# A change to a kernel

A Trainium2 kernel in Tile. Each change is traced through the code before it is run; then its result is given, and at the end why.

## The inputs

From the reference program:

~~~python
D_MODEL = 1024
BATCH = 1
SEQ = 1024
DEPTH = 2
HEAD_DIM = 64
N_HEADS = D_MODEL // HEAD_DIM
D_FF = 4 * D_MODEL
DECAY_LORA = 64
AAA_LORA = 64
GATE_LORA = 160
N_SHIFT_MIX = 6
BLOCK_Q = 128
N_A_LAYERS = DEPTH // 2
N_B_LAYERS = DEPTH - N_A_LAYERS
NORM_EPS = 1e-6
GN_EPS = 64e-5
kernel_name = "rwkv7_fox_yoco_hybrid"
_drawn_inputs = setup_inputs
def setup_inputs(seed: int = 0) -> dict:
    key = jax.random.key(seed)
    ks = iter(jax.random.split(key, 40))
    D, H, N, F = D_MODEL, N_HEADS, HEAD_DIM, D_FF
    nA, nB = N_A_LAYERS, N_B_LAYERS
    nrm = lambda shape, s: s * jax.random.normal(next(ks), shape, jnp.float32)
    gain = lambda shape: 1.0 + nrm(shape, 0.05)
    decay_base = jnp.linspace(-6.5, -1.5, D, dtype=jnp.float32)
    inp = {}
    inp["x"] = jax.random.normal(next(ks), (BATCH, SEQ, D), jnp.float32)
    inp["rwkv_norm_g"] = gain((nA, D))
    inp["rwkv_mu"] = jax.random.uniform(next(ks), (nA, N_SHIFT_MIX, D), jnp.float32)
    inp["rwkv_w_rkv"] = nrm((nA, 3, D, D), D ** -0.5)
    inp["rwkv_w0"] = decay_base[None] + nrm((nA, D), 0.1)
    inp["rwkv_w1"] = nrm((nA, D, DECAY_LORA), D ** -0.5)
    inp["rwkv_w2"] = nrm((nA, DECAY_LORA, D), 0.1 * DECAY_LORA ** -0.5)
    inp["rwkv_a0"] = nrm((nA, D), 0.1)
    inp["rwkv_a1"] = nrm((nA, D, AAA_LORA), D ** -0.5)
    inp["rwkv_a2"] = nrm((nA, AAA_LORA, D), 0.1 * AAA_LORA ** -0.5)
    inp["rwkv_g1"] = nrm((nA, D, GATE_LORA), D ** -0.5)
    inp["rwkv_g2"] = nrm((nA, GATE_LORA, D), GATE_LORA ** -0.5)
    inp["rwkv_k_k"] = 0.85 + nrm((nA, D), 0.05)
    inp["rwkv_k_a"] = 1.0 + nrm((nA, D), 0.05)
    inp["rwkv_r_k"] = nrm((nA, H, N), 0.1)
    inp["rwkv_lnx_w"] = gain((nA, D))
    inp["rwkv_lnx_b"] = nrm((nA, D), 0.02)
    inp["rwkv_w_o"] = nrm((nA, D, D), 0.5 * D ** -0.5)
    inp["kv_norm_g"] = gain((D,))
    inp["kv_w"] = nrm((D, 2 * D + H), D ** -0.5)
    inp["kv_f_bias"] = jax.random.uniform(next(ks), (H,), jnp.float32, 0.5, 3.0)
    inp["k_norm_g"] = gain((H, N))
    inp["attn_norm_g"] = gain((nB, D))
    inp["attn_w_q"] = nrm((nB, D, D), D ** -0.5)
    inp["q_norm_g"] = gain((nB, H, N))
    inp["attn_w_o"] = nrm((nB, D, D), 0.5 * D ** -0.5)
    inp["mlp_norm_g"] = gain((DEPTH, D))
    inp["mlp_w_in"] = nrm((DEPTH, D, F), D ** -0.5)
    inp["mlp_w_out"] = nrm((DEPTH, F, D), 0.5 * F ** -0.5)
    return inp
def setup_inputs(seed=0):
    import zlib
    import numpy as np
    out = dict(_drawn_inputs(seed))
    spreads = {}
    factors = {'rwkv_w1': 8.0,
     'rwkv_w2': 8.0,
     'rwkv_a0': 4.564,
     'rwkv_a1': 4.69,
     'rwkv_a2': 4.699,
     'rwkv_k_k': 4.335,
     'rwkv_k_a': 3.537,
     'rwkv_lnx_w': 4.108,
     'rwkv_lnx_b': 8.0,
     'kv_norm_g': 4.897,
     'k_norm_g': 8.0,
     'attn_norm_g': 8.0,
     'q_norm_g': 8.0}
    for name, (base, spread) in spreads.items():
        noise = np.random.default_rng([zlib.crc32(name.encode()), seed]).standard_normal(out[name].shape)
        drawn = base * np.exp(spread * noise) if base else spread * noise
        out[name] = __import__('jax').numpy.asarray(drawn.astype(out[name].dtype))
    for name, factor in factors.items():
        out[name] = (out[name] * factor).astype(out[name].dtype)
    return out
~~~

## The kernel

This version passes the check below. Parts that the changes do not touch are left out, as marked.

~~~python
import math
from contextlib import ExitStack, nullcontext
import concourse.bass as bass
import concourse.tile as tile
from concourse import mybir
from concourse.masks import make_identity
F32 = mybir.dt.float32
F32R = mybir.dt.float32r
AF = mybir.ActivationFunctionType
ALU = mybir.AluOpType
AX = mybir.AxisListType
PSUM = bass.MemoryType.PSUM
DRAM = bass.MemoryType.DRAM
P = 128
T = 1024
D = 1024
H = 16
N = 64
NK = D // P
C = 64
NCH = T // C
HC = NCH // 2
# ... lines 23 to 32 left out
HALF = [slice(0, 64), slice(64, 128)]
ENG = {
    "m0": {"n0": "spss", "n1": "vvvvvvvv", "r": "vsvssvssssssssss", "Bh": "ssssssss", "Bl": "ppppvpvv", "t1":
        "vvvv", "t2": "vvvv", "t3": "vvvv", "t4": "vpvp", "T1h": "psps", "T1l": "vpvp", "T2h": "ssss", "T2l": "vvvv",
        "T3h": "svsv", "T3l": "vpvp", "T4h": "ssss", "T4l": "ppvv", "B22h": "ssvs", "B22l": "vpvp", "wh":
        "sssvsssssvssss", "wl": "pppppvppvpppvv", "wf": "vvvvvvvp"},
    "m1": {"n0": "vvvv", "n1": "vvvvvvvv", "r": "vssvssssssssssss", "Bh": "pvspssss", "Bl": "vpvvvppv", "t1":
        "vpvv", "t2": "vvvv", "t3": "pvpv", "t4": "pvvv", "T1h": "ssss", "T1l": "pppp", "T2h": "ssss", "T2l": "vvvv",
        "T3h": "vvss", "T3l": "vvvv", "T4h": "ssss", "T4l": "vpvv", "B22h": "sssp", "B22l": "pvpp", "wh":
        "ssssssssvvvvvp", "wl": "pppvpvvpvvvvpv", "wf": "ppppvvvv"},
    "q": {"n0": "vvvv", "n1": "vvsvvvvv", "r": "ssssssssssssssss", "Bh": "vvvvvvvv", "Bl": "vpvpvpvp", "t1": "ppvv",
        "t2": "vvvv", "t3": "vpvv", "t4": "vvvv", "T1h": "ssss", "T1l": "pppp", "T2h": "ssss", "T2l": "vpvv", "T3h":
        "spvv", "T3l": "vpvp", "T4h": "ssss", "T4l": "vpvp", "B22h": "vsss", "B22l": "vvpp", "wh": "spspsssssssvss",
        "wl": "vpvpvpvvvvpvpv", "wf": "pvvvvpvv", "wg": "ssssssssssssssss"},
}
class K:
    pass
def engine(k, e):
    return {"v": k.nc.vector, "s": k.nc.scalar, "p": k.nc.gpsimd}[e]
def copy_on(k, e, out, x):
    (k.nc.scalar.copy if e == "s" else engine(k, e).tensor_copy)(out, x)
def scale_on(k, e, out, x, col):
    if e == "s":
# ... lines 56 to 72 stand in the diff
    k.ident = cp.tile([P, P], F32, name="ident")
    make_identity(nc, k.ident)
# ... lines 75 to 81 stand in the diff
    vec = lambda ap: ap.rearrange("(c p) -> c p", p=P)
    heads = lambda ap: ap.rearrange("h (e f) -> (h e f)", f=1)
    groups = [[("rwkv_norm_g", vec(a["rwkv_norm_g"][0])),
               ([f"mu{j}" for j in range(6)], a["rwkv_mu"][0].rearrange("j (c p) -> (j c) p", p=P))],
              [("a0", vec(a["rwkv_a0"][0])), ("k_k", vec(a["rwkv_k_k"][0])),
               ("k_a", vec(a["rwkv_k_a"][0])), ("r_k", vec(heads(a["rwkv_r_k"][0]))),
               ("kv_norm_g", vec(a["kv_norm_g"])), ("attn_norm_g", vec(a["attn_norm_g"][0])),
               ("k_norm_g", vec(heads(a["k_norm_g"]))), ("q_norm_g", vec(heads(a["q_norm_g"][0]))),
               ("mlp_norm_g0", vec(a["mlp_norm_g"][0])), ("mlp_norm_g1", vec(a["mlp_norm_g"][1]))]]
    for g, group in list(enumerate(groups))[which:which + 1]:
        rows = pool.tile([P, P], F32, tag="rows", name="rows")
        names = []
        for name, ap in group:
            new = name if isinstance(name, list) else [name]
# ... lines 96 to 114 stand in the diff
    nc.gpsimd.dma_start(k.f_bias, a["kv_f_bias"].rearrange("(h o) -> h o", o=1))
    def derive(name, src, mul, add):
        t = k.const.tile([P, NK], F32, name="c_" + name)
        nc.vector.tensor_scalar(t, k.col[src], mul, add, op0=ALU.mult, op1=ALU.add)
        k.col[name] = t
    derive("k_a1", "k_a", -0.5, 1.0)
    derive("k_ah", "k_a", 0.5, 0.0)
    derive("k_kh", "k_k", 0.5, 0.0)
    derive("a0h", "a0", 0.5, 0.0)
    derive("q_norm_g8", "q_norm_g", 0.125, 0.0)
def rwkv_keep(k):
    cp, dr = k.const, k.dram
# ... lines 127 to 129 left out
    k.d_vb = dr.tile([T, D], F32, name="d_vb")
# ... lines 131 to 136 left out
def prep_pools(k, prep, a, lp):
# ... lines 138 to 156 left out
def head_sums(k, xs):
    sums = k.psB.tile([P, HC, 2], F32, tag="psB", name="sums")
    for c in range(HC):
        k.nc.tensor.matmul(sums[:, c], flat(xs[c // 4][:, 2 * (c % 4):2 * (c % 4) + 2]), k.heads, start=True, stop=True)
    return sums
def beside(copy, dst, sums):
    for h, hs in enumerate(HALF):
        for c in range(2):
            copy(dst[hs, c::2], sums[HALF[c], :, h])
def prep_unit(k, p, hf, pool, kt, lora):
    nc, w = k.nc, k.pw
    cc = slice(HC * hf, HC * hf + HC)
    col = {n: a[:, p:p + 1] for n, a in k.col.items()}
# ... lines 170 to 172 left out
    a = lora_a(k, lora, p, hf)
    kt = kt[:, 512 * hf:512 * hf + 512].rearrange("p (c t) -> p c t", t=C)
    L = k.psA.tile(H3, F32, tag="psA", name="L")
# ... lines 176 to 179 left out
    nc.scalar.activation(E[:, :, 1:C + 1], L, AF.Exp, scale=-0.5 * EXPH)
    Em = tl("Em")
    nc.scalar.activation(Em, L, AF.Exp, scale=0.5 * EXPH)
# ... lines 183 to 187 left out
    nc.scalar.activation(sq, kt, AF.Square, scale=col["k_k"])
    nc.vector.scalar_tensor_tensor(KK, kt, col["k_k"], E[:, :, 0:C], op0=ALU.mult, op1=ALU.mult)
    nc.sync.dma_start(k.d_KR[cc, :, p, 0].rearrange("c q t -> q c t"), KK)
    nc.vector.tensor_tensor(Em, kt, Em, op=ALU.mult)
    nc.vector.tensor_scalar(BK[:, :, 0, :], a, 1.0, col["k_kh"], op0=ALU.add, op1=ALU.mult)
    nc.vector.tensor_tensor(BK[:, :, 0, :], Em, BK[:, :, 0, :], op=ALU.mult)
    nc.scalar.activation(a, a, AF.Identity, scale=col["k_ah"], bias=col["k_a1"])
    nc.vector.tensor_tensor(BK[:, :, 1, :], Em, a, op=ALU.mult)
# ... lines 196 to 199 left out
def prep_pair(k, p, units):
# ... lines 201 to 204 left out
    np_ = [k.psA.tile([P, HC, C], F32, tag="psA", name="np_") for _ in HALF]
    for c in range(NCH):
        for h, hs in enumerate(HALF):
            _, KK, BK = units[c // HC]
# ... lines 209 to 220 left out
def prep_receptance(k, p, hf, pool):
# ... lines 222 to 228 left out
    kt = pool.tile([P, HC, C], F32, tag=v, name="kr", bufs=n)
# ... lines 230 to 241 left out
def prep_inverse(k, b):
# ... lines 243 to 245 left out
    ones = Tb.rearrange("p g t m -> p g (t m)")
    nc.gpsimd.memset(ones, 0.0)
    nc.gpsimd.memset(ones[:, :, 0:1024:33], 1.0)
    for j in range(31):
        n, m = 31 - j, j + 1
        S = [P, 2, n, m]
# ... lines 252 to 259 left out
def rec_pools(k, ctx, a):
    nc, tc = k.nc, k.tc
    k.rc = ctx.enter_context(tc.tile_pool(name="rc", bufs=1, reuse_waits="tile"))
    k.rw = ctx.enter_context(tc.tile_pool(name="rw", bufs=2, reuse_waits="tile"))
    k.rw1 = ctx.enter_context(tc.tile_pool(name="rw1", bufs=1, reuse_waits="tile"))
    k.rzz = ctx.enter_context(tc.tile_pool(name="rzz", bufs=2, reuse_waits="tile"))
# ... lines 266 to 268 left out
    k.psA = ctx.enter_context(tc.tile_pool(name="rpA", bufs=3, space=PSUM, reuse_waits="tile"))
# ... lines 270 to 279 left out
    for half in range(2):
# ... lines 281 to 292 left out
    def matmul(self, *args, **kw):
        return self.tc.keep_in_program_order(self.tc.nc.tensor.matmul(*args, **kw))
    def transpose(self, *args):
        return self.tc.keep_in_program_order(self.tc.nc.tensor.transpose(*args))
# ... lines 297 to 334 left out
    aps = [k.psA.tile([P, 4, 2, C], F32, tag="psA", name="ap") for _ in HALF]
# ... lines 336 to 340 left out
def rec_turn(k, s, p4):
    tp = k.psA.tile([P, 4, P], F32, tag="psA", name="tp")
# ... lines 343 to 349 left out
    op = k.psA.tile([P, NK // 2, 32], F32, tag="psA", name="op")
# ... lines 351 to 360 left out
    op2 = k.psA.tile([P, NK // 2, 32], F32, tag="psA", name="op2")
# ... lines 362 to 429 left out
    nc.vector.tensor_tensor(Y, Y, rs.unsqueeze(2).broadcast_to(S3), op=ALU.mult)
# ... lines 431 to 438 left out
    zp = k.psA.tile([P, NK, C], F32, tag="psA", name="zp")
# ... lines 440 to 445 left out
def stage_recurrence(k, a, tile_of, gates):
    nc, tc = k.nc, k.tc
    with ExitStack() as ctx:
# ... lines 449 to 471 left out
        ss = k.rc.tile([P, NK], F32, name="ssx")
        def squares():
            while late:
                tt, zl = late.pop(0)
                tc.keep_in_program_order(nc.scalar.activation(zl.rearrange("p a b -> p (a b)"), xt[tt], AF.Square,
                                                              accum_out=ss[:, tt:tt + 1]))
# ... lines 478 to 500 left out
        def gate(s):
            c = s["c"]
            if c % 2 == 0:
                zs.append([k.rzz.tile([P, NK, P], F32R, tag=t, name=t) for t in ("zh", "zl")])
# ... lines 505 to 586 left out
        raw = first_half(k, xt, k.col["mlp_norm_g0"], "spss", "vsvssvss", k.rz, lambda i: [hn[i]],
                         lambda: k.psA.tile([P, 512], F32, tag="psA", name="tp"))
        def last_row(junk, pool):
            ss = pool.tile([P, 1], F32, name="ss")
# ... lines 591 to 598 left out
def split(k, pool, src, shape, hi_eng, lo_eng, tag="", dst=None):
# ... lines 600 to 609 left out
    lo_eng.tensor_tensor(lo, src, hi.bitcast(F32), op=ALU.subtract)
    return hi, lo
def load_w(k, ap, shape, q=None, hi_eng=None, lo_eng=None, gain=None):
    nc = k.nc
    raw = k.wp.tile([P, 1024], F32, tag="raw", name="raw", bufs=k.rawb)
    n = 1
    for d in shape[1:]:
        n *= d
    part = shape[0]
    def view(t):
        v = t[:part, :n]
        return v.rearrange("p (a b) -> p a b", b=shape[2]) if len(shape) == 3 else v
    (q or nc.sync).dma_start(view(raw), ap)
    hi = k.wp.tile([P, 1024], F32R, tag="whi", name="whi")
    lo = k.wp.tile([P, 1024], F32R, tag="wlo", name="wlo")
    if gain is not None:
        for j in range(shape[1]):
            nc.scalar.mul(view(hi)[:, j], view(raw)[:, j], gain[:, j:j + 1])
            nc.vector.scalar_tensor_tensor(view(lo)[:, j], view(raw)[:, j], gain[:, j:j + 1],
                                           view(hi)[:, j].bitcast(F32), op0=ALU.mult, op1=ALU.subtract)
# ... lines 630 to 638 left out
def row_squares(k, x, junk, ss):
    with k.tc.high_priority(offset=PRIO):
        k.nc.scalar.activation(junk, x, AF.Square, accum_out=ss)
def rows_rstd(k, pool, ss, rstd):
    with k.tc.high_priority(offset=PRIO):
        k.nc.vector.tensor_tensor(ss[:, 0], ss[:, 0], ss[:, 1], op=ALU.add)
        rsqrt_small(k, pool, rstd, ss[:, 0], 1.0 / D, 1e-6, tag="r")
def norm_T(k, ps_tile, xt, emit, tile_of, eng, half):
    hts = []
    for i in range(4 * half, 4 * half + 4):
        h = tile_of(i)
        with nullcontext() if half else k.tc.high_priority(offset=PRIO):
            for j, t in enumerate(h):
                n = D // len(h)
                scale_on(k, eng[i % 4], t, xt[i][:, j * n:j * n + n], k.rstd[i])
        hts.append(h)
    for kt in range(NK):
        tp = ps_tile()
        for j, h in enumerate(hts):
            h, c = h[kt * len(h) // NK], kt % (NK // len(h)) * P
            k.pe.transpose(tp[:, j * P:j * P + P], h[:, c:c + P], k.ident)
        emit(kt, half, tp)
def cols_of(pair, s):
    return pair[0][..., s], pair[1][..., s]
def proj_pairs(k, ps, xs, w, emit, lo_eng):
    nc = k.nc
    wv = w.rearrange("(k p) e -> p k e", p=P)
    G = w.shape[1] // 256
# ... lines 667 to 669 left out
    for g in range(G):
        pcs, nxt = nxt, pieces(g + 1) if g + 1 < G else None
        o = [[ps.tile([P, 512], F32, tag="mm", name="mm") for _ in range(2)] for _ in range(2)]
        for i, e in [(i, e) for i in range(NK) for e in range(2)] if g in (0, G - 1) else \
                [(i, e) for e in range(2) for i in range(NK)]:
            hi, lo = pcs[i // 4]
            es = slice(e * P, e * P + P)
            for wt, part in ((hi, 0), (hi, 1), (lo, 0)):
                for half in range(2):
                    nc.tensor.matmul(o[e][half], wt[:, i % 4, es], xs[i][part][:, 512 * half:512 * half + 512],
                                     start=i == 0 and wt is hi and part == 0, stop=i == NK - 1 and wt is lo)
            if i == NK - 1:
                emit(2 * g + e, o[e])
def proj_tokens(k, bank, xs, w, emit, lo_eng):
    wv = w.rearrange("(k p) e -> p k e", p=P)
    G, B = w.shape[1] // 256, T // 256
    for g in range(G):
        pcs = [load_w(k, wv[:, 4 * q:4 * q + 4, 256 * g:256 * g + 256], [P, 4, 256], lo_eng=lo_eng) for q in range(2)]
        os_ = [bank().rearrange("p (j e) -> p j e", j=2) for _ in range(B)]
        for i, b in [(i, b) for i in range(NK) for b in range(B)] if g in (0, G - 1) else \
                [(i, b) for b in range(B) for i in range(NK)]:
            o, (xh, xl), (wh, wl) = os_[b], xs[i], (t[:, i % 4] for t in pcs[i // 4])
            for j in range(2):
                ts = slice((2 * b + j) * P, (2 * b + j + 1) * P)
                for n, (x, y) in enumerate(((xh, wh), (xh, wl), (xl, wh))):
                    k.nc.tensor.matmul(o[:, j], x[:, ts], y, start=j == 0 and i == 0 and n == 0,
# ... lines 696 to 731 stand in the diff
    with ExitStack() as ctx, ExitStack() as prep:
        hp = ctx.enter_context(tc.tile_pool(name="a_h", bufs=1, reuse_waits="tile"))
        hT = [hp.tile([P, T + 1], F32, name=f"hT{i}") for i in range(NK)]
        k.wp = ctx.enter_context(tc.tile_pool(name="a_w", bufs=3, reuse_waits="tile"))
        k.rawb = 2
        mp = ctx.enter_context(tc.tile_pool(name="a_mix", bufs=8, reuse_waits="tile"))
        tp_ = ctx.enter_context(tc.tile_pool(name="a_t", bufs=2, reuse_waits="tile"))
        ps = ctx.enter_context(tc.tile_pool(name="a_ps", bufs=4, space=PSUM, reuse_waits="tile"))
# ... lines 740 to 747 stand in the diff
            with tc.high_priority(offset=PRIO):
                for i in range(NK):
                    t = tp_.tile([P, T], F32, tag="t", name="t")
                    nc.scalar.mul(t, hT[i][:, 1:T + 1], mu1[:, i:i + 1])
                    nc.vector.scalar_tensor_tensor(t, hT[i][:, 0:T], mu[:, i:i + 1], t, op0=ALU.mult, op1=ALU.add)
# ... lines 753 to 759 stand in the diff
        def tick():
            if live:
                with tc.high_priority(offset=PRIO):
                    prep_pair(k, *live.pop(0))
        def emit_k(e, o):
            kt = tp_.tile([P, T], F32, tag="o", name="kt", bufs=3)
            for hf in range(2):
                nc.scalar.copy(kt[:, 512 * hf:512 * hf + 512], o[hf])
            if e % 2 == 0:
                lora_w(k, lora, e // 2)
            units = []
            for hf in range(2):
                units.append(prep_unit(k, e, hf, tp_, kt, lora))
                tick()
            live.append((e, units))
        proj_pairs(k, ps, xk, wr[1], emit_k, nc.vector)
# ... lines 776 to 781 left out
        with tc.high_priority(offset=GP):
            loads = [prep_receptance(k, 0, hf, tp_) for hf in range(2)]
        def emit_r(e, o):
            with tc.high_priority(offset=PRIO):
                kr = []
                for hf in range(2):
                    kr.append(receptance(k, e, hf, o[hf], *loads.pop(0)))
                    if e + 1 < NK:
                        loads.append(prep_receptance(k, e + 1, hf, tp_))
                nc.scalar.copy(k.bon[:, :, 2 * e:2 * e + 2], head_sums(k, kr))
            if e == 1:
                prep_inverse(k, 0)
        proj_pairs(k, ps, xr, wr[0], emit_r, nc.vector)
        prep_inverse(k, 1)
        xv = mix(3)
        lnb = k.pi.tile([P, D], F32, name="lnb")
        nc.sync.dma_start(lnb, a["rwkv_lnx_b"].broadcast_to([P, D]))
        def emit_v(g, b, o):
            tv = tp_.tile([P, 2, 256], F32, tag="v", name="tv", bufs=3)
            nc.scalar.copy(tv, o)
# ... lines 802 to 806 left out
            else:
                nc.vector.tensor_tensor(vb, tv.rearrange("p j (h v) -> p j h v", v=N),
                                        k.bon[:, 2 * b:2 * b + 2, 4 * g:4 * g + 4].unsqueeze(3).broadcast_to([P, 2, 4, N]),
                                        op=ALU.mult)
            vb = vb.rearrange("p j h v -> p j (h v)")
            nc.vector.tensor_tensor(vb, vb, lnb[:, 256 * g:256 * g + 256].unsqueeze(1).broadcast_to([P, 2, 256]), op=ALU.add)
            nc.sync.dma_start(k.d_vb[256 * b:256 * b + 256, 256 * g:256 * g + 256].rearrange("(j t) e -> t j e", t=P), vb)
            nc.scalar.dma_start(k.d_v[256 * b:256 * b + 256, 256 * g:256 * g + 256].rearrange("(j t) e -> t j e", t=P), tv)
        turn = iter(range(P))
        def bank():
            pool, tag = (k.psA, "psA") if next(turn) % 7 < 3 else (ps, "mm")
            return pool.tile([P, 512], F32, tag=tag, name="mm")
        proj_tokens(k, bank, xv, wr[2], emit_v, nc.vector)
        prep.close()
        tile_of = right()
        with tc.high_priority(offset=GP):
            weights = gate_weights(k, a, tile_of)
        xg = mix(5)
        k.wo_early = ExitStack()
        k.woe = k.wo_early.enter_context(tc.tile_pool(name="r_we", bufs=1, side="right", reuse_waits="tile"))
# ... lines 827 to 864 stand in the diff
        nc.sync.dma_start(raw[64 * q:64 * q + 64], a["rwkv_w2"][0])
    bias = tp_.tile([P, D], F32, tag="o", name="l_rb", bufs=3)
    nc.gpsimd.memset(bias[64:128], 0.0)
    for q in (64, 96):
        nc.sync.dma_start(bias[q:q + 1], a["rwkv_w0"])
    nc.vector.tensor_copy(wh, raw)
    nc.vector.tensor_tensor(wl[0:64], raw[0:64], wh[0:64].bitcast(F32), op=ALU.subtract)
    nc.vector.tensor_copy(wl[64:128], bias[64:128])
    nc.vector.tensor_tensor(wl[96:97], bias[96:97], wl[64:65].bitcast(F32), op=ALU.subtract)
    raw = tp_.tile([P, D], F32, tag="o", name="l_ra", bufs=3)
    for q in range(2):
        nc.sync.dma_start(raw[64 * q:64 * q + 64], a["rwkv_a2"][0])
    ah, al = (lp.tile([P, D], F32R, name=f"la{n}") for n in "hl")
    split(k, None, raw, None, nc.vector, nc.vector, dst=(ah, al))
    return (ZW, ZB, wh, wl), (ZA, ah, al)
def lora_w(k, lora, g):
    nc = k.nc
    ZW, ZB, wh, wl = lora[0]
    fs = slice(256 * g, 256 * g + 256)
    k.th = []
    for b in range(4):
        o = k.psA.tile([P, 2, 256], F32, tag="psA", name="lw_ps")
        for j in range(2):
            ts = slice(P * (2 * b + j), P * (2 * b + j) + P)
            nc.tensor.matmul(o[:, j], ZW[:, ts], wh[:, fs], start=j == 0, stop=False)
            nc.tensor.matmul(o[:, j], ZB[:, ts], wl[:, fs], start=False, stop=j == 1)
        t = k.pw.tile([P, 2, 256], F32, tag=f"th{b}", name=f"th{b}")
        nc.scalar.activation(t, o, AF.Tanh, scale=0.5)
        nc.scalar.add(t, t, 1.0)
        k.th.append(t)
def lora_a(k, lora, p, hf):
    nc = k.nc
    ZA, ah, al = lora[1]
    fs, s = slice(p * P, p * P + P), slice(512 * hf, 512 * hf + 512)
    o = k.psA.tile([P, 512], F32, tag="psA", name="la_ps")
    nc.tensor.matmul(o, ah[:, fs], ZA[:, s], start=True, stop=False)
    nc.tensor.matmul(o, al[:, fs], ZA[:, s], start=False, stop=True)
    t = k.pw.tile([P, HC, C], F32, tag="a", name="a", bufs=2)
    nc.scalar.activation(flat(t), o, AF.Tanh, scale=0.5, bias=k.col["a0h"][:, p:p + 1])
    return t
def wo_raw(k, a, pool, i, bufs, pin):
    wv = a["rwkv_w_o"][0].rearrange("(j q h v) e -> j h q v e", q=2, h=2, v=C)
    raw = pool.tile([P, D], F32, tag="woraw", name="woraw", bufs=bufs)
    for q, hs in enumerate(HALF):
        pin(k.nc.sync.dma_start(raw[hs], wv[i // 2, i % 2, q]))
    return raw
def gate_weights(k, a, tile_of):
# ... lines 912 to 916 left out
    raws = [k.wp.tile([P, 1024], F32, tag="raw", name="raw", bufs=2) for _ in range(2)]
# ... lines 918 to 920 left out
    for h in range(2):
        turn = lambda t: t.rearrange("p (j q h v) -> p h j q v", q=2, h=2, v=C)[:, h]
        put = lambda t: t.rearrange("p (j h q v) -> p h j q v", q=2, h=2, v=C)[:, h]
        split(k, None, turn(raws[0]), None, nc.scalar, nc.gpsimd, dst=(put(gh), put(gl)))
        nc.scalar.copy(put(g3)[0:96], turn(raws[1])[0:96])
        nc.gpsimd.tensor_tensor(put(g3)[64:96], turn(raws[1])[64:96], put(g3)[64:96].bitcast(F32), op=ALU.subtract)
    return ws, gh, gl, g3
def gate(k, weights, xg, bank, tp_, tile_of):
    nc, pin = k.nc, k.tc.keep_in_program_order
# ... lines 930 to 932 left out
    for half in range(2):
        s = slice(512 * half, 512 * half + 512)
        os_ = [bank() for _ in range(2)]
        for i in range(NK):
            xh, xl = cols_of(xg[i], s)
            for (wh, wl), o, m in zip(ws, os_, (128, 32)):
                for q, (w, x) in enumerate(((wh, xh), (wl, xh), (wh, xl))):
                    k.pe.matmul(o[0:m], w[:, i], x, start=i == 0 and q == 0, stop=i == NK - 1 and q == 2)
        for e, m in ((0, 128), (1, 32)):
            o = os_[e]
            t = tp_.tile([P, 512], F32, tag="v", name="sg", bufs=3)
            pin(nc.scalar.activation(t[0:m], o[0:m], AF.Tanh, scale=0.5))
            nc.vector.tensor_scalar(t[0:m], t[0:m], 0.5, 0.5, op0=ALU.mult, op1=ALU.add)
            nc.scalar.copy(hi[e][0:m, s], t[0:m])
            if e == 0:
                nc.vector.tensor_tensor(lo[:, s], t, hi[0][:, s].bitcast(F32), op=ALU.subtract)
# ... lines 949 to 953 left out
        for half in range(2):
# ... lines 955 to 971 left out
def operand_pools(k, ctx, names):
    return {n: ctx.enter_context(k.tc.tile_pool(name="x" + n, bufs=1, reuse_waits="tile")) for n in names.split()}
class Operands:
    def __init__(self, k, pools, gcol, raw, n0, r):
        self.k, self.pools, self.gcol, self.raw, self.n0, self.r, self.X = k, pools, gcol, raw, n0, r, {}
    def tile(self, name, part, dt=F32):
        return self.pools[name].tile([P, NK // 2, 512], dt, tag=part, name=f"x{part}{name}")
    def __getitem__(self, name):
        return [(self.X[name][0][:, i], self.X[name][1][:, i]) for i in range(NK // 2)]
    def split(self, name, src, step, place=None, pin=lambda x: x, each=None):
# ... lines 982 to 998 left out
        raw = self.raw
# ... lines 1000 to 1010 left out
        raw = self.raw
# ... lines 1012 to 1016 left out
        raw = self.raw
# ... lines 1018 to 1022 left out
    raw = {b: pool.tile([P, NK // 2, 512], F32, tag=f"KRz{i}", name="raw") for i, b in enumerate(("B11", "B21"))}
# ... lines 1024 to 1033 left out
def mlp_in(k, a, l, xt, row, z, raw):
    nc, tc, ps = k.nc, k.tc, k.ps
    with ExitStack() as ctx:
        def pool(name):
            return ctx.enter_context(tc.tile_pool(name=name, bufs=2, reuse_waits="tile"))
# ... lines 1039 to 1059 left out
        def part(src):
            S = [mp["parts"].tile([P, NK // 2, P], F32R, tag=t, name=t, bufs=5) for t in ("ah", "al")]
# ... lines 1062 to 1064 left out
        def square(x, o=None):
            nc.scalar.activation(x, x if o is None else o, AF.Relu)
            nc.scalar.activation(x, x, AF.Square)
# ... lines 1068 to 1081 left out
        def products(pr):
            A = load(pr)
            def form(dst, x, y, op):
                nc.vector.tensor_tensor(A[dst], A[x], A[y], op=op)
            for an, bn in ((n, dict(SEVEN)[n]) for n in IN_ORDER):
                src = an
                if an == "S2":
# ... lines 1089 to 1092 left out
                    src = "S"
                elif an == "S3":
                    form("A21", "A11", "A21", ALU.subtract)
                    src = "A21"
                elif an == "S4":
                    form("S", "A12", "S", ALU.subtract)
                    src = "S"
                ah, al = S1 if an == "S1" else part(A[src])
                o = ps.tile([P, 512], F32, tag="mm", name="mm")
# ... lines 1102 to 1128 left out
            o = [ps.tile([P, 512], F32, tag="mm", name="mm") for _ in range(2)]
# ... lines 1130 to 1140 left out
        with tc.high_priority(offset=PRIO):
            A = load(0, lambda h: row(2 + h))
# ... lines 1143 to 1151 left out
        X.second(xt, lambda: ps.tile([P, 512], F32, tag="mm", name="tp"))
        S1 = {n: part(A1[n]) for n in names}
        H.append([row(2 + f) for f in range(2)])
        A = load(0)
# ... lines 1156 to 1171 left out
    with k.tc.high_priority(offset=PRIO):
        pin(k.nc.scalar.activation(junk, d, AF.Square, accum_out=SS[g][:, h, t:t + 1]))
# ... lines 1174 to 1189 left out
def mlp_out(k, a, l, xt, row, out, norm, first, mid=None, early=None):
    nc, tc, ps = k.nc, k.tc, k.ps
    KP = F // 512
    with ExitStack() as ctx:
# ... lines 1194 to 1218 left out
        for names in (("A11", "A12"), ("S2", "S1"), ("S3", "S4"), ("A22",)):
            banks = {an: [ps.tile([P, 512], F32, tag="mm", name="mm") for _ in range(4)] for an in names}
            for q in range(KP):
# ... lines 1222 to 1233 left out
                elif names[0] == "S2":
                    b11, b12, b22 = (right(n, q) for n in ("B11", "B12", "B22"))
                    t1 = minus(b12, b12, b11)
# ... lines 1237 to 1243 left out
                if mid is not None and names == ("A22",) and q == KP // 2:
                    tps = [ps.tile([P, 512], F32, tag="mm", name="tp") for _ in range(4)]
# ... lines 1246 to 1293 left out
def forget_gates(k, a, ps, pool, sp, X):
    nc = k.nc
    raw = pool.tile([P, NK, H], F32, tag="wf", name="wf", bufs=1)
    nc.sync.dma_start(raw, a["kv_w"][:, 2 * D:2 * D + H].rearrange("(k p) e -> p k e", p=P))
    nc.vector.tensor_tensor(raw, raw, k.col["kv_norm_g"].unsqueeze(2).broadcast_to([P, NK, H]), op=ALU.mult)
    S = pool.tile([P, NK, 48], F32R, tag="wfs", name="wfs", bufs=1)
    nc.gpsimd.memset(S.bitcast(F32), 0.0)
    split(k, None, raw, None, nc.vector, nc.vector, dst=(S[:, :, 0:H], S[:, :, 32:32 + H]))
# ... lines 1302 to 1305 left out
    for half in range(2):
        s = slice(512 * half, 512 * half + 512)
        o = ps.tile([P, 512], F32, tag="mm", name="mm")
# ... lines 1309 to 1324 left out
    nc.scalar.activation(e_, e_, AF.Ln, bias=1.0)
# ... lines 1326 to 1331 left out
def proj_seven(k, ps, p0, p1, p2, pool, w_tile, tick, X, w, gain, emit, number):
    nc = k.nc
    A = {}
# ... lines 1335 to 1345 left out
    for q, (an, bn) in enumerate([("A11", "B11"), ("A12", "B21"), ("S1", "T1"), ("S2", "T2"), ("S3", "T3"),
# ... lines 1347 to 1356 left out
        src = A[an if an[0] == "A" else "A21" if an == "S3" else "S"]
# ... lines 1358 to 1360 left out
        o = [ps.tile([P, 512], F32, tag="mm", name="mm") for _ in range(2)]
# ... lines 1362 to 1385 left out
def qkv_first(k, a, pool):
    ws = []
    for h in range(2):
        ws.append(pool.tile([P, NK // 2, 512], F32, tag="w", name="w", bufs=2))
# ... lines 1390 to 1399 left out
def stage_qkv(k, a, xt, xs, raw, p0, W, late):
    nc, tc, ps = k.nc, k.tc, k.ps
    with ExitStack() as ctx:
# ... lines 1403 to 1415 left out
        def heads_T(dst, gcol, f0):
            def norm(Cs):
                with tc.high_priority(offset=PRIO):
                    n = len(Cs)
                    o3 = [C[:, b].rearrange("p (h n) -> p h n", n=N) for C in Cs for b in range(2)]
                    ss = sp.tile([P, 2 * n, 8], F32, tag=f"hss{n}", name="hss")
# ... lines 1422 to 1429 left out
            def emit(fh, th, Cb, wait=4, normed=False):
                if not normed:
                    norm([Cb])
                def turn():
                    for j in range(2):
                        tp = ps.tile([P, 512], F32, tag="mm", name="tp")
                        for q in range(4):
                            c0 = 256 * (q % 2) + j * P
                            k.pe.transpose(tp[:, q * P:q * P + P], Cb[:, q // 2, c0:c0 + P], k.ident)
                        f = f0 + 256 * fh + j * P
                        t = pool.tile([P, 512], F32, tag="ht", name="ht")
                        nc.scalar.mul(t, tp, gcol[:, f // P:f // P + 1])
                        nc.sync.dma_start(dst[f:f + P, 512 * th:512 * th + 512], t)
                later.append([wait, turn])
# ... lines 1444 to 1454 left out
        mm = lambda name: ps.tile([P, 512], F32, tag="mm", name=name)
# ... lines 1456 to 1462 left out
        pin = tc.keep_in_program_order
# ... lines 1464 to 1472 left out
        with tc.high_priority(offset=PRIO):
# ... lines 1474 to 1499 left out
        sp = ctx.enter_context(tc.tile_pool(name="q_s", bufs=3, reuse_waits="tile"))
# ... lines 1501 to 1515 left out
def stage_attention(k, a, op):
    nc, tc = k.nc, k.tc
    A, B = [], []
    wo = op.tile([P, D], F32, name="aw")
    with ExitStack() as ctx:
        lp, pp, vp, dp, bp, kp, kk = (ctx.enter_context(tc.tile_pool(name="t_" + n, bufs=b, reuse_waits="tile"))
                                      for n, b in (("l", 4), ("p", 2), ("v", 2), ("d", 4), ("b", 3), ("k", 2), ("kk", 2)))
        sp = ctx.enter_context(tc.tile_pool(name="t_s", bufs=6, reuse_waits="tile"))
        ps_s = ctx.enter_context(tc.tile_pool(name="t_ps", bufs=2, space=PSUM, reuse_waits="tile"))
        ps_t = ctx.enter_context(tc.tile_pool(name="t_pt", bufs=3, space=PSUM, reuse_waits="tile"))
# ... lines 1526 to 1528 left out
        raws = [kp.tile([P, T], F32, tag="raw", name="raw", bufs=4) for _ in range(4)]
        def scores(u):
            Q, K1, K2, SM, bias, diag = u.pair
# ... lines 1532 to 1556 left out
        def transposes(u, part):
# ... lines 1558 to 1563 left out
            if bn > 0:
                for j in range(2):
                    tp = ps_t.tile([P, 4, P], F32, tag="tp", name="tp")
# ... lines 1567 to 1584 left out
        def normalise(p, o_sb, SM, q):
            nc.vector.reciprocal(SM, SM)
            if p < NK - 1:
                tp = ps_t.tile([P, 4, P], F32, tag="tp", name="smT")[:, 0]
# ... lines 1589 to 1599 left out
            else:
                W = bp.tile([P, NK, 2, 64], F32, tag="b", name="W")
                nc.vector.tensor_copy(W, SM.rearrange("p j b -> p b j").unsqueeze(3).broadcast_to([P, NK, 2, 64]))
                A.append([op.tile([P, T], F32R, name=f"{x}a{p}") for x in ("hi", "lo")])
                for h in range(2):
                    hs = slice(512 * h, 512 * h + 512)
                    R = ps_t.tile([P, 4, P], F32, tag="tp", name="R")
# ... lines 1607 to 1610 left out
        def load(p, pin=lambda x: x):
# ... lines 1612 to 1614 left out
            Q = [kp.tile([P, T], F32R, tag=f"Q{j}", name=f"Q{j}") for j in range(2)]
            bias, diag = [], []
            SM = sp.tile([P, 2, NK], F32, tag="SM", name="SM", bufs=2)
# ... lines 1618 to 1625 left out
                t = raws.pop() if raws else kp.tile([P, T], F32, tag="raw", name="raw", bufs=4)
# ... lines 1627 to 1657 left out
        with tc.high_priority(offset=PRIO):
# ... lines 1659 to 1684 left out
def stage_attn_out(k, a, xt, A, B, mid):
    nc, tc, ps = k.nc, k.tc, k.ps
    with ExitStack() as ctx:
        up = ctx.enter_context(tc.tile_pool(name="w_u", bufs=1, reuse_waits="tile"))
        junk = up.tile([P, D], F32, name="junk")
        ss = up.tile([P, NK], F32, name="ss")
# ... lines 1691 to 1693 left out
            raw = rp.tile([P, D], F32, tag="raw", name="awraw", bufs=2)
# ... lines 1695 to 1717 left out
        banks = lambda: [ps.tile([P, 512], F32, tag="mm", name="mm") for _ in range(2)]
# ... lines 1719 to 1731 left out
def trunk(ctx, tc, a, out):
# ... lines 1733 to 1735 left out
    k.const = ctx.enter_context(tc.tile_pool(name="const", bufs=1, reuse_waits="tile"))
# ... lines 1737 to 1745 left out
    k.rstd = [k.rstd4[i // 4][:, i % 4:i % 4 + 1] for i in range(NK)]
# ... lines 1747 to 1749 left out
    def psum(stack):
        k.ps = stack.enter_context(tc.tile_pool(name="ps", bufs=8, space=PSUM, reuse_waits="tile"))
    def blocks(i):
        return k.rz.tile([P, 2, T], F32, tag=f"KRz{i}", name="z")
    with ExitStack() as xs, ExitStack() as c2:
        def right():
            xp = xs.enter_context(tc.tile_pool(name="xr", bufs=1, side="right", reuse_waits="tile"))
# ... lines 1757 to 1760 left out
        xt, raw = stage_recurrence(k, a, k.right, steps)
# ... lines 1762 to 1765 left out
        raw, q0 = {}, []
        def early(an, q):
            if (an, q) == ("S3", 4):
                q0.append(qkv_first(k, a, qw))
            elif (an, q) == ("A22", 2):
                q0.append(q0[0]())
# ... lines 1772 to 1774 left out
    with ExitStack() as c2:
        with tc.tile_pool(name="oT", bufs=1, side="right", reuse_waits="tile") as op:
# ... lines 1777 to 1783 left out
            stage_attn_out(k, a, xt, *o, lambda hn: raw.update(first_half(
                k, xt, k.col["mlp_norm_g1"], "vvvv", "vssvssss", k.rz, hn,
                lambda: k.ps.tile([P, 512], F32, tag="mm", name="tp"))))
# ... lines 1787 to 1809 left out
~~~

## The check

Each version is built for the chip and then run in the instruction-level simulator with its race detector on. The run must end, and the outputs must be finite and agree with the reference within bounds. A version can fail by a data race, a semaphore race, a deadlock, NaN or inf, wrong values, a read of memory that it has not written, or a refusal by the build. The simulator fills memory that was never written with NaN and refuses most reads of bytes that still belong to an earlier tile. Tile gives a tile its slot at its first write; tiles of one tag take their slots in the order in which the code first writes them, while other ready work may be reordered; a deadlock over slots is found when the kernel is built.

## Change 1, to the kernel above

~~~diff
--- before.py
+++ after.py
@@ -56,17 +56,17 @@
         k.nc.scalar.mul(out, x, col)
     else:
         engine(k, e).tensor_scalar(out, x, col, None, op0=ALU.mult)
-def rsqrt_small(k, pool, out, x, scale, eps, tag=""):
+def rsqrt_small(k, pool, out, x, scale, eps, tag="", pin=lambda x: x):
     nc = k.nc
     shape = list(x.shape)
     v = pool.tile(shape, F32, tag="rs_v" + tag, name="rs_v")
     t = pool.tile(shape, F32, tag="rs_t" + tag, name="rs_t")
-    nc.scalar.activation(t, x, AF.Ln, scale=scale, bias=k.eps[eps][0:shape[0]])
-    nc.vector.tensor_scalar(v, x, -0.5 * scale, -0.5 * eps, op0=ALU.mult, op1=ALU.add)
-    nc.scalar.activation(out, t, AF.Exp, scale=-0.5)
-    nc.vector.tensor_tensor(v, v, out, op=ALU.mult)
-    nc.vector.tensor_tensor(v, v, out, op=ALU.mult)
-    nc.vector.scalar_tensor_tensor(out, v, 1.5, out, op0=ALU.add, op1=ALU.mult)
+    pin(nc.scalar.activation(t, x, AF.Ln, scale=scale, bias=k.eps[eps][0:shape[0]]))
+    pin(nc.vector.tensor_scalar(v, x, -0.5 * scale, -0.5 * eps, op0=ALU.mult, op1=ALU.add))
+    pin(nc.scalar.activation(out, t, AF.Exp, scale=-0.5))
+    pin(nc.vector.tensor_tensor(v, v, out, op=ALU.mult))
+    pin(nc.vector.tensor_tensor(v, v, out, op=ALU.mult))
+    pin(nc.vector.scalar_tensor_tensor(out, v, 1.5, out, op0=ALU.add, op1=ALU.mult))
 def make_consts(k):
     nc = k.nc
     cp = k.const
@@ -75,7 +75,7 @@
     k.eps = {e: cp.tile([P, 1], F32, name=f"eps{i}") for i, e in enumerate((1e-6, 64e-5))}
     for e, t in k.eps.items():
         nc.vector.memset(t, e)
-def load_cols(k, a, pool, ps, which):
+def load_cols(k, a, pool, which):
     nc = k.nc
     if which == 0:
         k.col = {}
@@ -96,19 +96,20 @@
             nc.gpsimd.dma_start(rows[8 * len(names):8 * (len(names) + len(new))], ap)
             names += new
         n = 8 * len(names)
-        tp = ps.tile([P, P], F32, tag="mm", name="pc_ps")
-        nc.tensor.transpose(tp[:, :n], rows[:n, :], k.ident[:n, :n])
+        tp = k.psB.tile([P, P], F32, tag="psB", name="pc_ps")
+        k.pe.transpose(tp[:, :n], rows[:n, :], k.ident[:n, :n])
         cols = k.const.tile([P, n], F32, name=f"cols{g}")
-        nc.vector.tensor_copy(cols, tp[:, :n])
+        k.tc.keep_in_program_order(nc.vector.tensor_copy(cols, tp[:, :n]))
         for i, name in enumerate(names):
             k.col[name] = cols[:, 8 * i:8 * i + 8]
         if g == 0:
+            mug, nmug = (k.const.tile([P, 6, NK], F32, name=x) for x in ("c_mug", "c_nmug"))
+            gn = cols[:, 0:8].unsqueeze(1).broadcast_to([P, 6, NK])
+            k.tc.keep_in_program_order(nc.vector.tensor_tensor(
+                mug, cols[:, 8:56].rearrange("p (j c) -> p j c", c=NK), gn, op=ALU.mult))
+            k.tc.keep_in_program_order(nc.vector.tensor_tensor(nmug, gn, mug, op=ALU.subtract))
             for j in range(6):
-                t1 = k.const.tile([P, NK], F32, name=f"c_mug{j}")
-                nc.vector.tensor_tensor(t1, k.col[f"mu{j}"], k.col["rwkv_norm_g"], op=ALU.mult)
-                t2 = k.const.tile([P, NK], F32, name=f"c_nmug{j}")
-                nc.vector.tensor_tensor(t2, k.col["rwkv_norm_g"], t1, op=ALU.subtract)
-                k.col[f"mug{j}"], k.col[f"nmug{j}"] = t1, t2
+                k.col[f"mug{j}"], k.col[f"nmug{j}"] = mug[:, j], nmug[:, j]
     if which == 0:
         return
     k.f_bias = k.const.tile([H, 1], F32, name="f_bias")
@@ -696,36 +697,70 @@
                                        stop=j == 1 and i == NK - 1 and n == 2)
             if i == NK - 1:
                 emit(g, b, o)
-def mix_input(k, a, hT, ps, early):
-    nc, tc = k.nc, k.tc
+def mix_input(k, a, hT, ps, tp_):
+    nc, tc, pin = k.nc, k.tc, k.tc.keep_in_program_order
     with tc.tile_pool(name="a_x", bufs=8, reuse_waits="tile") as xp, \
             tc.tile_pool(name="a_s", bufs=3, reuse_waits="tile") as sp:
-        hts = []
+        xs, ss, hts = [], [], {}
         for i in range(NK):
             nc.vector.memset(hT[i][:, 0:1], 0.0)
+        for i in range(NK):
             x = xp.tile([P, D], F32, tag="x", name="x")
-            nc.sync.dma_start(x, a["x"][0, i * P:i * P + P, :])
-            ss = sp.tile([P, 1], F32, tag="ss", name="ss")
+            pin(nc.sync.dma_start(x, a["x"][0, i * P:i * P + P, :]))
+            xs.append(x)
+            if i == 3:
+                raw = lora_raw(k, a, tp_)
+        def square(i):
+            ss.append(sp.tile([P, 1], F32, tag="ss", name="ss"))
             junk = sp.tile([P, D], F32, tag="junk", name="junk")
-            nc.scalar.activation(junk, x, AF.Square, accum_out=ss)
+            pin(nc.scalar.activation(junk, xs[i], AF.Square, accum_out=ss[i]))
+        def scale(i):
             rstd = sp.tile([P, 1], F32, tag="rstd", name="rstd")
-            rsqrt_small(k, sp, rstd, ss, 1.0 / D, 1e-6)
-            nc.vector.tensor_scalar(x, x, rstd, None, op0=ALU.mult)
-            hts.append(x)
-            if i == 3:
-                load_cols(k, a, sp, ps, 0)
-                early()
-            if i % 4 == 3:
-                t0 = 1 + 128 * (i - 3)
-                for kt in range(NK):
-                    tp = ps.tile([P, 512], F32, tag="mm", name="tp")
-                    for j in range(4):
-                        nc.tensor.transpose(tp[:, j * P:j * P + P], hts[i - 3 + j][:, kt * P:kt * P + P], k.ident)
-                    if kt % 2:
-                        nc.vector.tensor_copy(hT[kt][:, t0:t0 + 512], tp)
-                    else:
-                        nc.scalar.copy(hT[kt][:, t0:t0 + 512], tp)
-        load_cols(k, a, sp, ps, 1)
+            rsqrt_small(k, sp, rstd, ss[i], 1.0 / D, 1e-6, pin=pin)
+            pin(nc.vector.tensor_scalar(xs[i], xs[i], rstd, None, op0=ALU.mult))
+        def turn(i, tps):
+            for kt, tp in tps.items():
+                j = i % 4 * P
+                k.pe.transpose(tp[:, j:j + P], xs[i][:, kt * P:kt * P + P], k.ident)
+        def banks(order, kt=0):
+            pools = {"m": (ps, "mm"), "a": (k.psA, "psA"), "b": (k.psB, "psB")}
+            return {kt + i: pools[x][0].tile([P, 512], F32, tag=pools[x][1], name="tp") for i, x in enumerate(order)}
+        def put(half, tps):
+            t0 = 1 + 512 * half
+            for kt, tp in tps.items():
+                if kt % 2:
+                    pin(nc.vector.tensor_copy(hT[kt][:, t0:t0 + 512], tp))
+                else:
+                    pin(nc.scalar.copy(hT[kt][:, t0:t0 + 512], tp))
+        for i in range(4):
+            square(i)
+            if i == 1:
+                load_cols(k, a, sp, 0)
+            if i == 0:
+                scale(0)
+                tps = banks("mmmmaaa")
+            else:
+                if i == 1:
+                    tps.update(banks("b", 7))
+                    turn(0, tps)
+                scale(i)
+                turn(i, tps)
+        square(4)
+        W = [lora_weights(k, raw, tp_, "nmug")]
+        put(0, tps)
+        o = lora_sums(k, ps, W[0], hT, 0, 1)
+        scale(4)
+        W.append(lora_weights(k, raw, tp_, "mug"))
+        for i in range(5, NK):
+            square(i)
+            scale(i)
+        for kt, order in ((0, "aaabmmm"), (7, "a")):
+            tps = banks(order, kt)
+            for i in range(4, NK):
+                turn(i, tps)
+            put(1, tps)
+        load_cols(k, a, sp, 1)
+    return W, o
 def stage_mix(k, a, right):
     nc, tc = k.nc, k.tc
     rwkv_keep(k)
@@ -740,8 +775,7 @@
         k.psA = ctx.enter_context(tc.tile_pool(name="psA", bufs=3, space=PSUM, reuse_waits="tile"))
         k.psB = ctx.enter_context(tc.tile_pool(name="psB", bufs=1, space=PSUM, reuse_waits="tile"))
         wr = a["rwkv_w_rkv"][0]
-        lw = []
-        mix_input(k, a, hT, ps, lambda: lw.extend(lora_weights(k, a, tp_)))
+        W, z1p = mix_input(k, a, hT, ps, tp_)
         def mix(j):
             res = []
             mu, mu1 = k.col[f"mug{j}"], k.col[f"nmug{j}"]
@@ -753,7 +787,7 @@
                     res.append(split(k, mp, t, [P, T], nc.scalar, nc.vector))
             return res
         lp = prep.enter_context(tc.tile_pool(name="a_l", bufs=1, reuse_waits="tile"))
-        lora = lora_in(k, a, hT, ps, lp, lw, tp_)
+        lora = lora_in(k, a, hT, ps, lp, W, z1p, tp_)
         xk = mix(2)
         prep_pools(k, prep, a, lp)
         live = []
@@ -827,38 +861,44 @@
         k.woraw = [wo_raw(k, a, k.woe, i, 2, tc.keep_in_program_order) for i in EARLY[:2]]
         with tc.high_priority(offset=GP):
             return gate(k, weights, xg, bank, tp_, tile_of)
-def lora_weights(k, a, tp_):
+def lora_raw(k, a, tp_):
+    raw = tp_.tile([P, NK, P], F32, tag="t", name="l_raw")
+    for i, src in enumerate((a["rwkv_w1"][0], a["rwkv_a1"][0])):
+        k.tc.keep_in_program_order(k.nc.sync.dma_start(raw[:, :, 64 * i:64 * i + 64],
+                                                       src.rearrange("(k p) e -> p k e", p=P)))
+    return raw
+def lora_weights(k, raw, tp_, of):
+    W = tp_.tile([P, NK, P], F32, tag="o", name="l_w", bufs=3)
+    for i, j in enumerate((1, 4)):
+        s = slice(64 * i, 64 * i + 64)
+        k.tc.keep_in_program_order(k.nc.vector.tensor_tensor(
+            W[:, :, s], raw[:, :, s], k.col[f"{of}{j}"].unsqueeze(2).broadcast_to([P, NK, 64]), op=ALU.mult))
+    return W
+def lora_sums(k, ps, w, hT, half, sh, o=None):
+    o = ps.tile([P, 512], F32, tag="mm", name="z1p") if o is None else o
+    for i in range(NK):
+        k.pe.matmul(o, w[:, i], hT[i][:, sh + 512 * half:sh + 512 * half + 512], start=i == 0 and sh == 1,
+                    stop=i == NK - 1 and sh == 0)
+    return o
+def lora_in(k, a, hT, ps, lp, W, o, tp_):
     nc = k.nc
-    raw = tp_.tile([P, NK, P], F32, tag="t", name="l_raw")
-    W = [tp_.tile([P, NK, P], F32, tag="o", name=f"l_w{i}", bufs=3) for i in range(2)]
-    for i, (src, j) in enumerate(((a["rwkv_w1"][0], 1), (a["rwkv_a1"][0], 4))):
-        s = slice(64 * i, 64 * i + 64)
-        nc.sync.dma_start(raw[:, :, s], src.rearrange("(k p) e -> p k e", p=P))
-        for w, n in zip(W, (f"nmug{j}", f"mug{j}")):
-            nc.gpsimd.tensor_tensor(w[:, :, s], raw[:, :, s], k.col[n].unsqueeze(2).broadcast_to([P, NK, 64]),
-                                    op=ALU.mult)
-    return W
-def lora_in(k, a, hT, ps, lp, W, tp_):
-    nc = k.nc
-    z1 = tp_.tile([P, T], F32, tag="t", name="z1")
     ZW, ZB, ZA = (lp.tile([P, T], F32R, name=n) for n in ("ZW", "ZB", "ZA"))
-    ones = tp_.tile([P, T], F32, tag="t", name="l_one")
+    ones = tp_.tile([P, 512], F32, tag="v", name="l_one", bufs=3)
     nc.gpsimd.memset(ones[64:128], 1.0)
-    nc.scalar.copy(ZB[64:128], ones[64:128])
     for half in range(2):
         s = slice(512 * half, 512 * half + 512)
-        o = ps.tile([P, 512], F32, tag="mm", name="z1p")
-        for i in range(NK):
-            for w, sh in ((W[0], 1), (W[1], 0)):
-                nc.tensor.matmul(o, w[:, i], hT[i][:, sh + 512 * half:sh + 512 * half + 512],
-                                 start=i == 0 and sh == 1, stop=i == NK - 1 and sh == 0)
-        nc.scalar.activation(z1[0:64, s], o[0:64], AF.Tanh)
-        nc.vector.tensor_copy(z1[64:128, s], o[64:128])
-        nc.scalar.copy(ZW[0:64, s], z1[0:64, s])
-        nc.scalar.copy(ZA[64:128, s], z1[64:128, s])
+        nc.scalar.copy(ZB[64:128, s], ones[64:128])
+        z1 = tp_.tile([P, 512], F32, tag="v", name="z1", bufs=3)
+        if half:
+            o = lora_sums(k, ps, W[0], hT, half, 1)
+        lora_sums(k, ps, W[1], hT, half, 0, o)
+        nc.scalar.activation(z1[0:64], o[0:64], AF.Tanh)
+        nc.vector.tensor_copy(z1[64:128], o[64:128])
+        nc.scalar.copy(ZW[0:64, s], z1[0:64])
+        nc.scalar.copy(ZA[64:128, s], z1[64:128])
         nc.gpsimd.tensor_copy(ZB[0:64, s], ZW[0:64, s].bitcast(F32))
-        nc.vector.tensor_tensor(ZW[64:128, s], z1[0:64, s], ZW[0:64, s].bitcast(F32), op=ALU.subtract)
-        nc.vector.tensor_tensor(ZA[0:64, s], z1[64:128, s], ZA[64:128, s].bitcast(F32), op=ALU.subtract)
+        nc.vector.tensor_tensor(ZW[64:128, s], z1[0:64], ZW[0:64, s].bitcast(F32), op=ALU.subtract)
+        nc.vector.tensor_tensor(ZA[0:64, s], z1[64:128], ZA[64:128, s].bitcast(F32), op=ALU.subtract)
     raw = tp_.tile([P, D], F32, tag="o", name="l_rw", bufs=3)
     wh, wl = (lp.tile([P, D], F32R, name=f"lw{n}") for n in "hl")
     for q in range(2):
~~~

### Trace

1. Hunks in order.
 - `rsqrt_small` gains `pin`, identity by default, around six existing instructions.
 - `load_cols` loses `ps`. Its transpose goes to `k.psB`, tag "psB", through `k.pe`. Twelve `[P, NK]` tiles become `c_mug` and `c_nmug`, each `[P,6,8]`.
 - `mix_input` is rewritten: x loads first, then squares, scales and transposes, over eight banks (mm 4, psA 3, psB 1). It opens a lora sum between the halves and returns `W, o`.
 - `stage_mix` calls change.
 - `lora_weights` splits into `lora_raw` and `lora_weights`, and `lora_sums` is taken out of `lora_in`. `lora_in` uses tag "v" tiles `[P,512]` in place of "t" tiles `[P,T]`.

2. Signatures and names. `mix_input(k, a, hT, ps, tp_)` matches its call. `lora_in(k, a, hT, ps, lp, W, z1p, tp_)` matches `(k, a, hT, ps, lp, W, o, tp_)`. The three `load_cols` uses carry four arguments. `k.psA` and `k.psB` are assigned just above the call, and `tp_` exists. `k.pe` is used by `gate` inside the same stage in the old code, but its assignment lies in left-out lines, so whether it precedes `mix_input` cannot be read here. The printed lines of `stage_mix` show no assignment of it.

3. Are the merged columns indexed right? Group 0 has names `rwkv_norm_g`, then mu0 to mu5, so n = 56. Gain is columns 0:8 and mu_j is 8+8j. `cols[:, 8:56].rearrange("p (j c) -> p j c", c=NK)` gives `[P,6,8]` with the same j. `gn` is broadcast to `[P,6,8]`. mug = mu*g and nmug = g - mug, as before. Both products read SBUF from partition 0, so the two-input quadrant rule of the Trainium skill's VectorE page is met. `mug[:, j]` is `[P,8]`, and `mu1[:, i:i + 1]` slices it legally. The two distinct names give two tiles in the bufs=1 pool, the way `ZW, ZB, ZA` are made.

4. First half, slot by slot. i=0: square(0), scale(0), `banks("mmmmaaa")` names kt 0..3 in mm, 4..6 in psA. Nothing is written yet. i=1: square(1), then `load_cols` writes psB through `pc_ps` and the vector copy reads it. Only then does `banks("b", 7)` name kt 7, first written in turn(0). So the single psB slot goes pc_ps, then kt 7, and the PE order (pc transpose, turn 0) agrees. scale(1), turn(1); i=2 and i=3 repeat with j = 256 and 384. Each turn writes 8 banks at columns j:j+128, so four turns fill all 512.

5. Does a later transpose in a bank destroy the earlier columns? The PSUM page of the Trainium skill says a first-matmul flag clears bits and not data, and no transpose accumulates. The four blocks in a bank stay intact.

6. Is each xs[i] scaled before its transposes? turn(0) is written after scale(0); turn(1) follows scale(1). xs has 8 slots for 8 tiles, so no x slot is recycled. `ss` has 3 slots: square(3) takes ss[0]'s slot, after scale(0); square(4) takes ss[1]'s, after scale(1). square(7) takes ss[4]'s, after scale(4). rstd, rs_v and rs_t rotate by three with their readers already emitted. The list `ss` has index i when `scale(i)` reads it, since squares run 0..7 in order.

7. `put(0, tps)`: t0 = 1, columns 1:513 of hT[0..7], even on scalar, odd on vector. `lora_sums(k, ps, W[0], hT, 0, 1)` then asks for the fifth mm tile, a slot released by `put`. It reads columns 1:513, all written. start is true only at i=0; stop is false throughout because sh=1. The group remains open in that bank.

8. Could the open group be damaged before it resumes? Bits belong to bank and quadrant, and the bank is held by `o`. Second half: `"aaabmmm"` needs psA 3 (kt 4..6 released), psB 1 (kt 7 released), and mm 3; with `o` holding one of four, exactly three remain. After `put(1)` the pair `(7, "a")` takes a psA slot released by it. Nothing asks for a fourth mm while `o` lives. `load_cols` 1 uses psB after kt 3 is copied out. In `lora_in`, half 0, `lora_sums(k, ps, W[1], hT, half, 0, o)` adds with start false and stops at i=7. The bank survives because `o` holds it; the count shows that the other tiles find their slots.

9. Can the pinned orders form a cycle? Scalar: sq0, ln0, exp0, ..., sq4, copies kt 0,2,4,6, ln4, exp4. Vector: scale chain, cols, mug, nmug, ..., W0, odd copies, scale 4, W1. PE: pc, turns 0..3, eight sums, turns 4..7 for seven banks, turns 4..7 for the last. Sync: x0..x3, two raw loads, x4..x7. Every dependency points backward in emission: W0 needs raw and nmug; sums need put(0); turn(4) needs scale(4); the last psA bank needs put(1) of the first seven. First writes within each tag follow the same order. No wait points forward.

10. hT coverage. `put(1)` writes 513:1025 of the T+1 = 1025 columns. Column 0 gets its memset before any x work. `W[1]` at half 0 reads 0:512, half 1 reads 512:1024; `W[0]` at half 1 reads 513:1025. All are written before use in program order, so Tile has the dependencies.

11. The weights. `lora_raw` fills columns 0:64 and 64:128 for every k. `lora_weights` uses j=1 and 4 for the same halves; W[0] is nmug with shift 1 and W[1] is mug with shift 0, matching the removed pairs. Tag "o", 3 slots: W0, W1, l_rw, then l_rb in a released one, such as W0's, whose last reader is the half 1 sum, already emitted.

12. `lora_in` temporaries. `ones` writes 64:128 by 512 columns, and only `ones[64:128]` is read, once per half, so ZB[64:128] is complete. z1 per half is 0:64 by Tanh and 64:128 by copy, then read as `z1[0:64]` with `ZW[0:64, s]` and `z1[64:128]` with `ZA[64:128, s]`. Input starts agree in quadrant. Tag "v" holds ones, z1, z1: three tiles for three slots, and each is 2048 bytes, the size of `tv`. With the "t" uses gone, l_raw alone takes one "t" slot and `mix` gets the other, then l_raw's after W1.

13. Engine legality. GpSimd keeps only SBUF memset and copy; the PSUM reads are on vector and scalar. The weight products moved from GpSimd to vector read SBUF. Final `load_cols` work, such as a0h, comes before `lora_a`, which needs it.

14. Weighing. The riskiest access is the accumulation left open in `o` across the second half's transposes; it closes on `(0, "aaabmmm"), (7, "a")`, three mm slots beside the held one. What stays uncertain is the unseen creation of `k.pe`. No fault was followed to a failure, so the forecast is a pass.

Verdict before the run: it passes the check (chance of passing: 88 in 100).

### Result

The version passed the check.

## Why change 1 passed

A near version deadlocked:

~~~text
DeadlockException: Deadlock detected!
Tile l_rb_487 (needed by I-488, InstMemset from kernel.py::906) is waiting for a slot of tag 'o' of pool 'a_t' (bufs=3); all of that tag's slots are held by l_rw_482, l_w_282, l_w_312.
Tile tp_361 (needed by I-369, InstMatmult from kernel.py::297) is waiting for a slot of tag 'psA' of pool 'psA' (bufs=3); all of that tag's slots are held by tp_354, tp_355, tp_356.
Tile whi_595 (needed by I-597, InstTensorCopy from kernel.py::608) is waiting for a slot of tag 'whi' (without tag= or offset=, a tile's tag is its name) of pool 'a_w' (bufs=3); all of that tag's slots are held by whi_577, whi_583, whi_589.
[cut]
~~~

From that version to this one:

~~~diff
--- before.py
+++ after.py
@@ -720,13 +720,13 @@
             pin(nc.vector.tensor_scalar(xs[i], xs[i], rstd, None, op0=ALU.mult))
         def turn(i, tps):
-            for kt in range(NK):
+            for kt, tp in tps.items():
                 j = i % 4 * P
-                k.pe.transpose(tps[kt][:, j:j + P], xs[i][:, kt * P:kt * P + P], k.ident)
-        def banks(order):
+                k.pe.transpose(tp[:, j:j + P], xs[i][:, kt * P:kt * P + P], k.ident)
+        def banks(order, kt=0):
             pools = {"m": (ps, "mm"), "a": (k.psA, "psA"), "b": (k.psB, "psB")}
-            return [pools[x][0].tile([P, 512], F32, tag=pools[x][1], name="tp") for x in order]
+            return {kt + i: pools[x][0].tile([P, 512], F32, tag=pools[x][1], name="tp") for i, x in enumerate(order)}
         def put(half, tps):
             t0 = 1 + 512 * half
-            for kt, tp in enumerate(tps):
+            for kt, tp in tps.items():
                 if kt % 2:
                     pin(nc.vector.tensor_copy(hT[kt][:, t0:t0 + 512], tp))
@@ -742,5 +742,5 @@
             else:
                 if i == 1:
-                    tps += banks("b")
+                    tps.update(banks("b", 7))
                     turn(0, tps)
                 scale(i)
@@ -755,8 +755,9 @@
             square(i)
             scale(i)
-        tps = banks("aaabmmma")
-        for i in range(4, NK):
-            turn(i, tps)
-        put(1, tps)
+        for kt, order in ((0, "aaabmmm"), (7, "a")):
+            tps = banks(order, kt)
+            for i in range(4, NK):
+                turn(i, tps)
+            put(1, tps)
         load_cols(k, a, sp, 1)
     return W, o
~~~

The code is most fragile at the second half's eight transpose banks. Pool `psA` has 3 slots, `psB` 1 and `mm` 4, and the open lora sum `o` holds one `mm`, so seven are free. The near version asked for eight at once with `banks("aaabmmma")`, four of them "a".

There, `turn(4)` wrote all eight tiles. Its last transpose needed a fourth `psA` slot, and those slots are freed only by `put(1, tps)`, which follows `turn(7)`. Transposes issued through `k.pe` keep program order, so turns 5 to 7 sat behind the blocked one.

The message names this: `tp_361` waits for tag 'psA' (bufs=3), held by `tp_354`, `tp_355`, `tp_356`. These fit the eighth tile and the first three. The `l_rb_487` and `whi_595` waits are likely downstream of it.

In this version `for kt, order in ((0, "aaabmmm"), (7, "a"))` fills seven banks over all four turns, runs `put(1, tps)`, and only then first writes kt 7. `turn` and `put` iterate `tps.items()`, so each pass touches only its own banks. The deciding rule, that a tile takes a free slot of its tag at first write while pinned work keeps its order, comes from the stated Tile behaviour and `keep_in_program_order`; the message confirms the slot wait.

On a chip. No chip run of this version is shown, and a pass in the simulator leaves that open.

The trace in hindsight. The forecast was right. Step 8 decided it: three psA, one psB, three mm beside `o`, then kt 7 after `put(1)`; step 9 added the order.

False: step 2, "The three `load_cols` uses": there are two calls and one definition. Step 5, "no transpose accumulates": the PSUM page says this of 1- and 2-byte elements, and these are F32. The page's note on four transposes packed into one bank, with disjoint columns, supports the result. Step 13, "GpSimd keeps only SBUF memset and copy": `load_cols` still issues `nc.gpsimd.dma_start`.

Step 2 left the creation of `k.pe` open because its lines are left out; the pass settles that it exists in time.

To carry over. When program-ordered transposes sweep several PSUM tiles before any is copied out, count the tiles per tag against its bufs, less any bank held by an open accumulation; a tile beyond that count must be first written after the copy that frees a slot.
